# A change to a kernel

A Trainium2 kernel in raw Bass. Each change is traced through the code before it is run; then its result is given, and at the end why.

## The inputs

From the reference program:

~~~python
D_MODEL = 1024
BATCH = 1
SEQ = 256
DEPTH = 1
D_MIX = D_MODEL
D_ATTN = D_MIX // 2
HEAD_DIM_ATTN = 64
N_HEADS_ATTN = D_ATTN // HEAD_DIM_ATTN
D_MLSTM = D_MIX - D_ATTN
HEAD_DIM_MLSTM = 128
N_HEADS_MLSTM = D_MLSTM // HEAD_DIM_MLSTM
IN_SPLITS = (D_ATTN, 2 * D_ATTN, 3 * D_ATTN, 3 * D_ATTN + D_MLSTM, 3 * D_ATTN + 2 * D_MLSTM,
             3 * D_ATTN + 3 * D_MLSTM, 3 * D_ATTN + 3 * D_MLSTM + N_HEADS_MLSTM)
D_IN = 3 * D_ATTN + 3 * D_MLSTM + 2 * N_HEADS_MLSTM
DILATED_BRANCHES = ((128, 1), (512, 4), (2048, 16))
MAX_WINDOW = 2048
Q_BLOCK = 128
CONV_K = 4
MLSTM_CHUNK = 64
N_EXPERTS = 32
TOP_K = 4
D_FF = D_MODEL
SWIGLU_LIMIT = 7.0
SWIGLU_ALPHA = 1.702
EXPERT_BLOCK = 128
EPS = 1e-6
kernel_name = 'hybrid_dilated_attn_mlstm_moe'
_drawn_inputs = setup_inputs
def setup_inputs(seed: int = 0) -> dict:
    key = jax.random.key(seed)
    ks = jax.random.split(key, 20)
    def nrm(k, shape, scale):
        return scale * jax.random.normal(k, shape, jnp.float32)
    L = DEPTH
    return {
        'x': nrm(ks[0], (BATCH, SEQ, D_MODEL), 1.0),
        'norm1_g': 1.0 + nrm(ks[1], (L, D_MODEL), 0.1),
        'w_in': nrm(ks[2], (L, D_MODEL, D_IN), D_MODEL ** -0.5),
        'q_norm_g': 1.0 + nrm(ks[3], (L, HEAD_DIM_ATTN), 0.1),
        'k_norm_g': 1.0 + nrm(ks[4], (L, HEAD_DIM_ATTN), 0.1),
        'conv_w': nrm(ks[5], (L, CONV_K, D_MLSTM), CONV_K ** -0.5),
        'conv_b': nrm(ks[6], (L, D_MLSTM), 0.02),
        'w_mq': nrm(ks[7], (L, N_HEADS_MLSTM, HEAD_DIM_MLSTM, HEAD_DIM_MLSTM), HEAD_DIM_MLSTM ** -0.5),
        'w_mk': nrm(ks[8], (L, N_HEADS_MLSTM, HEAD_DIM_MLSTM, HEAD_DIM_MLSTM), HEAD_DIM_MLSTM ** -0.5),
        'b_igate': nrm(ks[9], (L, N_HEADS_MLSTM), 0.1),
        'b_fgate': jnp.linspace(3.0, 6.0, N_HEADS_MLSTM)[None, :] + nrm(ks[10], (L, N_HEADS_MLSTM), 0.1),
        'mh_norm_g': 1.0 + nrm(ks[11], (L, N_HEADS_MLSTM, HEAD_DIM_MLSTM), 0.1),
        'w_out': nrm(ks[12], (L, D_MIX, D_MODEL), D_MIX ** -0.5),
        'norm2_g': 1.0 + nrm(ks[13], (L, D_MODEL), 0.1),
        'w_router': nrm(ks[14], (L, D_MODEL, N_EXPERTS), D_MODEL ** -0.5),
        'b_router': nrm(ks[15], (L, N_EXPERTS), 0.01),
        'w_gate_up': nrm(ks[16], (L, N_EXPERTS, D_MODEL, 2 * D_FF), D_MODEL ** -0.5),
        'b_gate_up': nrm(ks[17], (L, N_EXPERTS, 2 * D_FF), 0.02),
        'w_down': nrm(ks[18], (L, N_EXPERTS, D_FF, D_MODEL), D_FF ** -0.5),
        'b_down': nrm(ks[19], (L, N_EXPERTS, D_MODEL), 0.02),
    }
def setup_inputs(seed=0):
    import zlib
    import numpy as np
    out = dict(_drawn_inputs(seed))
    spreads = {}
    factors = {'b_igate': 64.0, 'b_gate_up': 5.54, 'b_down': 6.461}
    for name, (base, spread) in spreads.items():
        noise = np.random.default_rng([zlib.crc32(name.encode()), seed]).standard_normal(out[name].shape)
        drawn = base * np.exp(spread * noise) if base else spread * noise
        out[name] = __import__('jax').numpy.asarray(drawn.astype(out[name].dtype))
    for name, factor in factors.items():
        out[name] = (out[name] * factor).astype(out[name].dtype)
    return out
~~~

## The kernel

This version passes the check below. Parts that the changes do not touch are left out, as marked.

~~~python
from contextlib import ExitStack
import numpy as np
import concourse.bass as bass
from concourse import mybir
F32 = mybir.dt.float32
BF16 = mybir.dt.bfloat16
I32 = mybir.dt.int32
U32 = mybir.dt.uint32
ALU = mybir.AluOpType
ACT = mybir.ActivationFunctionType
AX = mybir.AxisListType
P = 128
SEQ = 256
D = 1024
T = SEQ // P
KD = D // P
HALF = D // 2
BANK = 512
HA, DA = 8, 64
HM, DM = 4, 128
TAPS = 4
NE, TOPK = 32, 4
FF = D
CAP = 64
ACC = (2, 3, 4, 5)
TURN = (0, 1, 6, 7)
RUN = 2
DRUN = 4
GUN = KD // RUN
DN = KD // DRUN
KINDS = GUN + DN
PIECES = 12
PIECE = RUN * 2 * FF
LAP = 2
# ... lines 35 to 37 left out
TINT = (1, 0)
# ... lines 39 to 41 left out
MASKED = -1e30
TAKEN = 1000.0
SW = P + SEQ
# ... lines 45 to 49 left out
def attention_bias():
# ... lines 51 to 56 left out
    bias = np.where(count > 0, np.log(np.maximum(count, 1)), MASKED)[:, None, :] - slopes[None, :, None] * dist[:, None, :]
    return np.where(count[:, None, :] > 0, bias, MASKED).astype(np.float32)
def tint(n):
    return TINT[(n - 1) % LAP]
LOAD_ORDER = [(n, k) for n in range(NE - 2) for k in range(KINDS)] + [(n, k) for n in (NE - 2, NE - 1) for k in range(GUN)] \
    + [(n, GUN + c) for n in (NE - 2, NE - 1) for c in range(DN)]
TURN_OF = {nk: i for i, nk in enumerate(LOAD_ORDER)}
def piece_of(n, k):
    return TURN_OF[n, k] % PIECES
# ... lines 66 to 72 stand in the diff
def layer_kernel(nc, x, norm1_g, w_in, q_norm_g, k_norm_g, conv_w, conv_b, w_mq, w_mk, b_igate, b_fgate,
                 mh_norm_g, w_out, norm2_g, w_router, b_router, w_gate_up, b_gate_up, w_down, b_down,
                 attn_bias, out):
    with ExitStack() as ctx:
        def sb(name, shape, dt=F32):
            return ctx.enter_context(nc.sbuf_tensor(name, shape, dt))
        def sem(name):
            return ctx.enter_context(nc.semaphore(name))
# ... lines 81 to 83 left out
        def down_piece(s):
            return ring[:, s * PIECE:(s + 1) * PIECE].rearrange("p (k n) -> p k n", k=DRUN)
        win = ring[:, 0:4 * PIECE].rearrange("p (b k n) -> p b k n", b=WINS, k=KD)
        wout = [ring[:, s * PIECE:(s + 1) * PIECE].rearrange("p (k n) -> p k n", k=4) for s in (8, 10)]
        half = 4 * PIECE
        place = [half]
        def in_second_half(words):
            at = place[0]
# ... lines 92 to 109 left out
        xres = sb("xres", [P, T, D])
# ... lines 111 to 119 left out
        ht = ring[:, 11 * PIECE:11 * PIECE + KD * SEQ].rearrange("p (k n) -> p k n", k=KD)
        mix_flat = ring[:, 11 * PIECE + KD * SEQ:12 * PIECE]
        mix_t = mix_flat.rearrange("p (k n) -> p k n", k=KD)
# ... lines 123 to 130 left out
        last_t = xe_flat[:, :]
# ... lines 132 to 135 left out
        brow = sb("brow", [P, len(TINT), BANK])
# ... lines 137 to 145 left out
        part_t = gate_buf[:, T * TOPK * NE:T * TOPK * NE + T * P].rearrange("p (t n) -> p t n", t=T)
        sig_buf = sb("sig_g", [P, BANK])
        sig_g = sig_buf[:, :]
        rows_a = sig_buf[0:HM, 0:SEQ]
        squares = sig_buf[:, :]
        up_buf = sb("up_c", [P, BANK])
        up_c = up_buf[:, :]
        wr = up_buf[:, 0:KD * NE].rearrange("p (k n) -> p k n", k=KD)
        br = up_buf[:, KD * NE:KD * NE + NE]
        eps = sb("eps", [P, 1])
        qkg = sb("qkg", [P, 2])
        ident = sb("ident", [P, P])
        ones = sb("ones", [P, P])
        before = s_sb[:, 0, 0:P]
# ... lines 160 to 163 left out
        g2_run = sb("g2_run", [P, KD])
        fold = sb("fold", [P, NE])
        ss1 = sb("ss1", [P, T])
        rs1 = sb("rs1", [P, T])
        small = pickg[:, :, :].rearrange("p t n -> p (t n)")
        ssqk, rsqk = (small[:, i * 2 * T * HA:(i + 1) * 2 * T * HA].rearrange("p (s t h) -> p s t h", s=2, t=T) for i in range(2))
        mx, nmx, den, rden = (small[:, 64 + i * HA * T:64 + (i + 1) * HA * T].rearrange("p (h t) -> p h t", h=HA) for i in range(4))
# ... lines 171 to 176 stand in the diff
        top_v = sig_buf[:, 2 * T * NE:2 * T * NE + T * 8].rearrange("p (t e) -> p t e", t=T)
        top_i = sb("top_i", [P, T, 8], U32)
        nv0 = sb("nv0", [P, T])
        gate4 = sb("gate4", [P, T, TOPK])
        gsum = sb("gsum", [P, T])
        gate = sb("gate", [P, T, NE])
        pos = sb("pos", [P, T, NE])
# ... lines 184 to 186 left out
        bank = [ctx.enter_context(nc.psum_tensor(f"bank{i}", [P, BANK], F32)) for i in range(8)]
# ... lines 188 to 192 left out
        ld_win = [sem(f"ld_win{b}") for b in range(6)]
        ld_win0b = sem("ld_win0b")
        ld_bias_a = sem("ld_bias_a")
        ld_wm = sem("ld_wm")
# ... lines 197 to 203 stand in the diff
        dve_step = sem("dve_step")
        act_step = sem("act_step")
        x_ms = sem("x_ms")
# ... lines 207 to 261 left out
        m_rs = sem("m_rs")
        m_out = sem("m_out")
        m_turned = sem("m_turned")
# ... lines 265 to 270 stand in the diff
        ss2_sum = sem("ss2_sum")
        wr_ready = sem("wr_ready")
        turned_x0 = sem("turned_x0")
        turned_x1 = sem("turned_x1")
        h2_turned = sem("h2_turned")
        logit_parts = sem("logit_parts")
        part_read = sem("part_read")
        logits = sem("logits")
        top_max = sem("top_max")
        top_ready = sem("top_ready")
# ... lines 281 to 310 left out
        act_turned = sem("act_turned")
        act_t_ready = sem("act_t_ready")
        d_used = sem("d_used")
# ... lines 314 to 320 stand in the diff
        def overflow(eng):
            eng.wait_ge(flag_ready, 1)
            return eng.value_load(flag[0:1, 0:1], min_val=0, max_val=1)
        block = ctx.enter_context(nc.Block())
        @block.sync
        def _(sp):
            def load_gu(e, h, s):
                sp.dma_start(gu_half(s), w_gate_up[0, e, h * RUN * P:(h + 1) * RUN * P, :].rearrange("(p j) n -> p j n", j=RUN))\
# ... lines 329 to 339 stand in the diff
                sp.dma_start(xres[:, t, :], x[0, t * P:(t + 1) * P, :]).then_inc(ld_x[t], 16)
            for k, loaded in ((0, ld_win[0]), (4, ld_win0b)):
                sp.dma_start(win[:, 0, k:k + 4, :], w_in0[:, k:k + 4, 0:HALF]).then_inc(loaded, 16)
# ... lines 343 to 348 left out
            sp.dma_start(vec_r[R_G2:R_G2 + KD, :], norm2_g[0].rearrange("(k n) -> k n", n=P)).then_inc(ld_vec, 16)
# ... lines 350 to 358 left out
            sp.dma_start(wr[:, :, :], w_router[0].rearrange("(k p) n -> p k n", p=P)).then_inc(ld_wr, 16)
# ... lines 360 to 362 left out
            for i in range(2):
                sp.dma_start(wout[i], w_out[0, i * HALF:(i + 1) * HALF].rearrange("(k p) n -> p k n", p=P)).then_inc(ld_wout[i], 16)
# ... lines 365 to 378 left out
            sp.wait_ge(half_mixed, 1)
            load_gu(1, 2, 8)
            sp.wait_ge(m_num, HM)
            load_gu(1, 3, 9)
# ... lines 383 to 389 stand in the diff
            def free_of(base, n, k):
                at = TURN_OF[n, k] - PIECES
                m, was = LOAD_ORDER[at]
                if was >= GUN:
                    return d_used, DN * base + DN * m + was - GUN + 1
                return gu_used, GUN * base + GUN * m + was + 1
            def next_gu(base, far, n):
                sp.wait_ge(brow_used, base + far + n - 1)
                load_brow(far + n, tint(n))
                for h in range(GUN):
                    used, count = free_of(base, n, h)
                    sp.wait_ge(used, count + (GUN if used is gu_used else DN) * far)
                    load_gu(far + n, h, piece_of(n, h))
            def next_d(base, far, n):
# ... lines 404 to 410 stand in the diff
                        next_gu(base, far, n)
                        next_d(base, far, n)
                for n in range(2 + LAP * LAPS, NE - 2):
# ... lines 414 to 421 left out
            with sp.If(more > 0):
                with sp.Fori(1, ROUNDS) as r:
                    base = r * NE
                    sp.wait_ge(d_used, DN * base)
                    for n in range(2):
                        load_brow(n, tint(n))
                        for h in range(GUN):
                            load_gu(n, h, piece_of(n, h))
                        for c in range(DN):
                            load_d(n, c, piece_of(n, GUN + c))
# ... lines 432 to 438 stand in the diff
        @block.gpsimd
        def _(pool):
            pool.memset(ident[:, :], 0.0).then_inc(pool_step, 1)
            pool.memset(ones[:, :], 1.0).then_inc(pool_step, 1)
            pool.iota(slot_i.rearrange("p (d n) -> p d n", d=2), pattern=[[0, 2], [1, CAP]], base=int(TAKEN),
# ... lines 444 to 469 left out
        def _(act_e):
            act = act_e
            act.dma_start(vec_r[R_G1:R_G1 + KD, :], norm1_g[0].rearrange("(k n) -> k n", n=P)).then_inc(ld_g1, 16)
# ... lines 473 to 529 left out
            for h in range(HA + 2):
                if h < HA:
                    act.wait_ge(s_max, h + 1)
                    for t in range(T):
                        lo, hi = (0, P) if t == 0 else (P, SW)
                        act.activation(p_a[:, h % 2, lo:hi], p_a[:, h % 2, lo:hi], ACT.Exp, bias=nmx[:, h, t:t + 1],
                                       accum_out=den[:, h, t:t + 1]).then_inc(s_exp, 1)
# ... lines 537 to 540 left out
                if h >= 2 and h % 2 == 0 and h <= 8:
                    n = h // 2 - 1
                    act.wait_ge(z_fill, n + 1)
                    if n < 2:
                        act.activation(vm[:, n, :, 0:DM], bank[n][:, :].rearrange("p (h n) -> p h n", h=HM),
                                       ACT.Copy).then_inc(fill_read, 1)
                    else:
                        act.activation(om[:, n - 2, :], bank[n - 2][:, :], ACT.Copy).then_inc(fill_read, 1)
                if h == 1:
                    act.wait_ge(cols_ready, 1)
                    act.activation(em[:, :, :], acol[:, 1], ACT.Exp).then_inc(em_ready, 1)
                if h == 2:
                    for m in range(HM):
                        act.wait_ge(m_arg, m + 1)
                        act.activation(e_m[:, m, :], e_m[:, m, :], ACT.Exp, scale=-1.0).then_inc(m_exp, 1)
                if h in (3, 4):
                    dst = (qm_t, km_t)[h - 3]
                    for i in range(2):
                        act.wait_ge(qkm, 2 * (h - 3) + i + 1)
                        act.activation(dst[:, 2 * i:2 * i + 2, :], bank[6 + i][:, :].rearrange("p (h n) -> p h n", h=2),
                                       ACT.Copy).then_inc(qkm_read, 1)
            for h in range(HM):
                act.wait_ge(den_read, T * HM)
                for t in range(T):
                    src = bank[6 * t + h // 2][:, (h % 2) * SEQ:(h % 2) * SEQ + DM]
                    if h + t:
                        act.wait_ge(m_ss, 2 * h + t)
                    act.activation(squares[:, 0:DM], src, ACT.Square, accum_out=ssm[:, t, h:h + 1]).then_inc(m_ss, 1)
            act.wait_ge(m_ms, 1)
            act.activation(rsm[:, :, :], ssm[:, :, :], ACT.Ln, scale=1.0 / DM, bias=eps[:, 0:1]).then_inc(act_step, 1)
            act.wait_ge(act_step, 6)
            act.activation(rsm[:, :, :], rsm[:, :, :], ACT.Exp, scale=-0.5).then_inc(m_rs, 1)
# ... lines 573 to 575 left out
            for h in range(HM):
                act.wait_ge(m_turned, h + 1)
                act.activation(mix_t[:, 4 + h, :], bank[TURN[h]][:, 0:SEQ], ACT.Copy,
                               scale=vec[:, R_MH + h:R_MH + h + 1]).then_inc(mix_m, 1)
            def square_x(t, c):
                act.wait_ge(x1_ready, 2 * t + c + 1)
                if t + c:
                    act.wait_ge(x1_ss, 2 * t + c)
                else:
# ... lines 585 to 610 stand in the diff
                               accum_out=gsum[:, t:t + 1]).then_inc(top_exp, 1)
            def gathered_rows(n, dst):
                act.wait_ge(gathered, n + 1)
                act.activation(dst, bank[7][:, :], ACT.Copy).then_inc(xr_ready, 1)
            act.preload_act_table_set("sigmoid_and_others")
            act.wait_ge(gathered_q0, 1)
            act.activation(up_c[:, 0:SEQ], bank[ROWS_AT[0]][:, 0:SEQ], ACT.Copy).then_inc(xr_ready, 1)
            act.wait_ge(gate_turned, 1)
            act.activation(gate_t, bank[6][:, 0:P], ACT.Copy).then_inc(bank6_read, 1)
            def slots(n, u, src):
                act.wait_ge(slots_turned, n + 1)
                act.activation(s_sb[:, u, :], src[:, 0:SEQ], ACT.Copy).then_inc(slots_ready, 1)
            def sigmoid(n):
                act.wait_ge(gate_cut, n + 1)
                act.activation(sig_g, gate_c, ACT.Sigmoid, scale=ALPHA).then_inc(sig_ready, 1)
            def turned(n, dst, src):
                act.wait_ge(act_turned, n + 1)
                act.activation(dst, src[:, :], ACT.Copy).then_inc(act_t_ready, 1)
            def down(n, src=bank[6]):
                act.wait_ge(d_used, DN * n + DN)
                act.wait_ge(y_spread, n + 1)
                act.activation(y_sb, src[:, :], ACT.Copy).then_inc(bank6_read, 1)
# ... lines 633 to 638 left out
            def experts(base):
# ... lines 640 to 651 left out
                slots(base + n + 1, tint(n + 1), bank[7])
                turned(base + n + 1, last_t, bank[7])
                down(base + n)
                down(base + n + 1, bank[0])
            experts(0)
            more = overflow(act)
            with act.If(more > 0):
# ... lines 659 to 667 stand in the diff
            def step(ins):
                steps[0] += 1
                ins.then_inc(dve_step, 1)
            def settle():
                dve.wait_ge(dve_step, steps[0])
            dve.memset(eps[:, :], EPS).then_inc(dve_consts, 1)
            dve.wait_ge(consts, 1)
            dve.tensor_reduce(fold[:, :], ident[:, :].rearrange("p (g e) -> p e g", e=NE), AX.X, ALU.add).then_inc(dve_consts, 1)
            for t in range(T):
                dve.wait_ge(x_rs, t + 1)
                dve.tensor_scalar(hn[:, t, :], xres[:, t, :], rs1[:, t:t + 1], None, ALU.mult).then_inc(x_norm, 1)
            dve.wait_ge(g1_turned, 1)
            dve.tensor_copy(vec[:, R_G1:R_G1 + KD], bank[0][:, 0:KD]).then_inc(g1_ready, 1)
            dve.wait_ge(g1_ready, 1)
            for t in range(T):
                for i in range(2):
                    dve.wait_ge(x_turned, 2 * t + i + 1)
                    dve.tensor_tensor(ht[:, 4 * i:4 * i + 4, t * P:(t + 1) * P],
                                      bank[4 + 2 * t + i][:, :].rearrange("p (k n) -> p k n", k=4),
                                      vec[:, R_G1 + 4 * i:R_G1 + 4 * i + 4].unsqueeze(2).broadcast_to([P, 4, P]),
                                      ALU.mult).then_inc(h_ready, 1)
            for s in range(2):
                for t in range(T):
                    dve.wait_ge(qk_sq, 2 * s + t + 1)
                    dve.tensor_reduce(ssqk[:, s, t, :], sq[:, t, :].rearrange("p (h n) -> p h n", h=HA), AX.X,
                                      ALU.add).then_inc(qk_ms, 1)
                if s == 0:
                    continue
                for s2 in range(2):
                    dve.wait_ge(qk_rs, s2 + 1)
                    for t in range(T):
                        dve.tensor_tensor(qk_n[:, s2, t, :].rearrange("p (h n) -> p h n", h=HA),
                                          bank[2 * s2 + t][:, :].rearrange("p (h n) -> p h n", h=HA),
                                          rsqk[:, s2, t, :].unsqueeze(2).broadcast_to([P, HA, DA]),
                                          ALU.mult).then_inc(qk_norm, 1)
# ... lines 703 to 743 left out
            def softmax(h):
# ... lines 745 to 749 left out
                for t in range(T):
                    lo, hi = (0, P) if t == 0 else (P, SW)
# ... lines 752 to 756 left out
            def normalise(h):
# ... lines 758 to 760 left out
                for t in range(T):
                    lo, hi = (0, P) if t == 0 else (P, SW)
# ... lines 763 to 775 left out
            for h in range(HA + 1):
                if h < HA:
                    softmax(h)
                if h == 0:
# ... lines 780 to 783 left out
                    dve.tensor_tensor(xc, conv, sig_c, ALU.mult).then_inc(xc_ready, 1)
# ... lines 785 to 792 left out
            for h in range(HM):
                dve.wait_ge(m_num, HM)
                for t in range(T):
                    at = (h % 2) * SEQ + DM
                    dve.tensor_copy(dm[:, t, h:h + 1], bank[6 * t + h // 2][:, at:at + 1]).then_inc(den_read, 1)
# ... lines 798 to 808 left out
            dve.tensor_tensor(ssm[:, :, :], ssm[:, :, :], dm[:, :, :], ALU.mult).then_inc(m_ms, 1)
# ... lines 810 to 813 left out
            for h in range(HM):
                for t in range(T):
                    o = om[:, t, h * DM:(h + 1) * DM]
                    dve.scalar_tensor_tensor(out=o, in0=bank[6 * t + h // 2][:, (h % 2) * SEQ:(h % 2) * SEQ + DM],
                                             scalar=rm[:, t, h:h + 1], in1=o, op0=ALU.mult, op1=ALU.mult).then_inc(m_out, 1)
            def add_x(t, c):
# ... lines 820 to 845 stand in the diff
                                              in1=br, op0=ALU.mult, op1=ALU.add))
                settle()
                dve.max(top_v[:, t, :], lg[:, t, :]).then_inc(top_max, 1)
                dve.wait_ge(top_max, t + 1)
                step(dve.max_index(top_i[:, t, :], top_v[:, t, :], lg[:, t, :]))
                settle()
                step(dve.tensor_tensor(eq[:, t], expert_no[:, :].unsqueeze(1).broadcast_to([P, TOPK, NE]),
# ... lines 853 to 859 stand in the diff
            def take(e):
# ... lines 861 to 871 stand in the diff
            step(dve.tensor_tensor(gate4[:, :, :], gate4[:, :, :], gsum[:, :].unsqueeze(2).broadcast_to([P, T, TOPK]), ALU.mult))
            settle()
            step(dve.tensor_tensor(eqg, eq, gate4[:, :, :].unsqueeze(3).broadcast_to([P, T, TOPK, NE]), ALU.mult))
# ... lines 875 to 877 left out
            dve.tensor_reduce(gate[:, :, :], eqg.rearrange("p t j e -> p t e j"), AX.X, ALU.add).then_inc(gates_ready, 1)
# ... lines 879 to 883 left out
            def expert(e, n, last=False):
# ... lines 885 to 891 left out
                dve.wait_ge(gu_used, GUN * n + GUN)
# ... lines 893 to 896 left out
                dve.scalar_tensor_tensor(out=up_c, in0=up_c, scalar=1.0, in1=gate_c, op0=ALU.add, op1=ALU.mult).then_inc(act_half, 1)
                dve.wait_ge(act_half, n + 1)
                dve.wait_ge(sig_ready, n + 1)
                dve.tensor_tensor(up_c, up_c, sig_g, ALU.mult).then_inc(act_ready, 1)
# ... lines 901 to 914 left out
            def any_left():
# ... lines 916 to 920 left out
                dve.tensor_scalar(flag[:, :], pm1[:, :], TAKEN + CAP, None, ALU.is_ge).then_inc(flag_ready, 1)
            experts(0, any_left)
            more = overflow(dve)
            with dve.If(more > 0):
                with dve.Fori(1, ROUNDS) as r:
                    base = r * NE
                    dve.wait_ge(pickg_ready, base)
                    dve.wait_ge(picked, base)
                    dve.tensor_scalar(pos[:, :, :], pos[:, :, :], -float(CAP), None, ALU.add).then_inc(moved, 1)
                    dve.wait_ge(moved, r)
# ... lines 931 to 939 stand in the diff
                for _ in range(n):
                    pe.matmul(bank[1][:, 0:P], ones[:, :], ident[:, :], start=True, stop=True)
            pe.wait_ge(consts, 1)
            keep_warm(WARM[0])
            for t in range(T):
# ... lines 945 to 950 left out
                if t == 0:
                    pe.wait_ge(ld_g1, 16)
                    pe.transpose(bank[0][:, 0:KD], vec_r[R_G1:R_G1 + KD, :], ident[0:KD, 0:KD]).then_inc(g1_turned, 1)
# ... lines 954 to 960 left out
            for t in range(T):
# ... lines 962 to 967 left out
                project(bank[t], 0, t, range(4, KD)).then_inc(z_q, 1)
# ... lines 969 to 989 left out
            for s in range(2):
                for t in range(T):
                    at = s * SEQ + t * P
# ... lines 993 to 1010 left out
            def score(h):
# ... lines 1012 to 1016 left out
                for t in range(T):
                    lo, hi = (0, P) if t == 0 else (P, SW)
# ... lines 1019 to 1026 left out
            def attend(j):
# ... lines 1028 to 1034 left out
                for r in range(2):
                    at = (2 * j + r) * DA
                    pe.matmul(dst[r * DA:(r + 1) * DA, :], v_a[:, 0, at:at + DA], pt_a[:, r, 0:SEQ], start=True, stop=False,
                              skip_group_check=True)
                for r in range(2):
                    at = (2 * j + r) * DA
# ... lines 1041 to 1062 left out
            def m_sum(h):
# ... lines 1064 to 1066 left out
                at = (h % 2) * SEQ
# ... lines 1068 to 1072 left out
            for h in range(HA + 2):
                if h < HA:
# ... lines 1075 to 1077 left out
                    if h == 0:
                        pe.wait_ge(rows_ready, 1)
                        for s, rows in ((0, rows_i), (1, rows_l)):
                            for t in range(T):
                                at = (s * T + t) * HM
# ... lines 1083 to 1112 left out
                if h in (6, 7):
                    m_score(h - 4)
            for h in range(HM):
                m_sum(h)
# ... lines 1117 to 1123 stand in the diff
            pe.wait_ge(pt_ready, HA)
            for t in range(T):
                for c in range(2):
                    mm = out_half(t, c, range(4))
            mm.then_inc(half_mixed, 1)
            pe.wait_ge(m_out, T * HM)
            for h in range(HM):
                for t in range(T):
                    mm = pe.transpose(bank[TURN[h]][:, t * P:(t + 1) * P], om[:, t, h * DM:(h + 1) * DM], ident[:, :])
                mm.then_inc(m_turned, 1)
            def turn_x(t, i):
                pe.wait_ge(x1_ready, 2 * t + i + 1)
                for k in range(4):
# ... lines 1137 to 1190 stand in the diff
                u = tint(n)
                u_lap = TINT.count(u)
                pe.wait_ge(gu_read, base + LAP * lap + n + 1)
                pe.wait_ge(ld_brow[u], 16 * (TINT_LOADS[u] * round_no + u_lap * lap + tints_before(n)) + 16)
# ... lines 1195 to 1199 left out
            def gather_first():
                for t in range(T):
                    pe.wait_ge((picked_t0, picked)[t], 1)
                    for q in range(2):
                        for c in range(2):
                            at = c * BANK + q * SEQ
# ... lines 1206 to 1216 left out
            def turn_rows(n, src, first=False):
                pe.wait_ge(xr_ready, n + 1)
                runs = src.rearrange("p (q m j) -> p q j m", q=2, j=RUN)
                for b in range(2 * RUN):
                    if first and b == RUN:
# ... lines 1222 to 1232 stand in the diff
                    mm = pe.matmul(bank[ACC[g]][:, :], gate_t[g * NE:(g + 1) * NE, :],
# ... lines 1234 to 1243 stand in the diff
                    if done and c:
                        mm.then_inc(done, 1)
                    mm = pe.matmul(bank[ACC[2 * t + c]][:, :], s_sb[c * CAP:(c + 1) * CAP, u, t * P:(t + 1) * P],
                                   y_sb[c * CAP:(c + 1) * CAP, :], start=False, stop=False, skip_group_check=True)
# ... lines 1248 to 1251 left out
            def turn_gates():
                pe.wait_ge(gates_ready, 1)
                for g in range(2 * T):
                    mm = pe.matmul(bank[6][g * NE:(g + 1) * NE, 0:P], gate[:, g // 2, :], ident[:, :], start=True, stop=True,
                                   skip_group_check=True)
                mm.then_inc(gate_turned, 1)
                pe.wait_ge(pmax_ready, 1)
                pe.transpose(bank[ACC[3]][0:1, 0:P], pmax[:, :], ident[:, :]).then_inc(pmax_turned, 1)
            def gate_up(base, lap, n, round_no, first=False):
                now = base + LAP * lap + n
# ... lines 1262 to 1265 left out
                else:
                    pe.wait_ge(xe_ready, now + 1)
                for k in range(KD):
# ... lines 1269 to 1273 left out
                    if k % RUN == 0:
                        pe.wait_ge(ld_piece[s], 16 * (PIECE_LOADS[s] * round_no + LOADS_A_LAP * lap + loads_before(n, k // RUN)) + 16)
                    for h in range(2):
                        for c in range(2):
                            at = h * FF + c * BANK
# ... lines 1279 to 1282 left out
            def turn_slots(now, dst):
                pe.wait_ge(pickg_ready, now + 1)
# ... lines 1285 to 1287 left out
            def turn_act(now, dst):
                pe.wait_ge(act_ready, now + 1)
                pe.wait_ge(slots_ready, now + 1)
                act_runs = up_c.rearrange("p (m j) -> p j m", j=DRUN)
                for j in range(DRUN):
                    mm = pe.transpose(dst[:, j * P:(j + 1) * P], act_runs[:, j, :], ident[:, :])
                mm.then_inc(act_turned, 1)
            def down(now, lap, n, round_no, turned, dst=bank[6], ks=range(KD)):
                pe.wait_ge(act_t_ready, now + 1)
                for k in ks:
                    s = piece_of(n, GUN + k // DRUN)
# ... lines 1299 to 1306 stand in the diff
                                       start=(k == 0), stop=(k == KD - 1), skip_group_check=True)
                    if k % DRUN == DRUN - 1:
                        mm.then_inc(d_used, 1)
            def expert(base, lap, n, round_no, meanwhile=None):
                now = base + LAP * lap + n
                gate_up(base, lap, n, round_no, meanwhile is not None)
                pe.wait_ge(bank6_read, now + 1)
# ... lines 1314 to 1323 left out
            def last_two(base, round_no):
                n = NE - 2
                now = base + n
                gate_up(base, 0, n, round_no)
                pe.wait_ge(bank6_read, now + 1)
                turn_slots(now, bank[6])
                for t in range(T):
                    spread(now - 1, tint(n - 1), t)
                gather(now + 1)
                turn_act(now, bank[6])
                turn_rows(now + 1, y_sb)
                gate_up(base, 0, n + 1, round_no)
                turn_slots(now + 1, bank[7])
# ... lines 1337 to 1350 stand in the diff
                for n in range(NE - LAST, NE - 2):
# ... lines 1352 to 1357 stand in the diff
            with pe.If(more > 0):
                with pe.Fori(1, ROUNDS) as r:
                    pe.wait_ge(bank6_read, r * NE + 1)
# ... lines 1361 to 1382 left out
~~~

## The check

Each version is built for the chip and then run in the instruction-level simulator with its race detector on. The run must end, and the outputs must be finite and agree with the reference within bounds. A version can fail by a data race, a semaphore race, a deadlock, NaN or inf, wrong values, a read of memory that it has not written, or a refusal by the build. The simulator fills memory that was never written with NaN and refuses most reads of bytes that still belong to an earlier tile.

## Change 1, to the kernel above

~~~diff
--- before.py
+++ after.py
@@ -66,7 +66,6 @@
 def loads_before(n, k):
     return TURN_OF[n, k] // PIECES
 PIECE_LOADS = [len(range(s, KINDS * NE, PIECES)) for s in range(PIECES)]
-END_PARTS = {(NE - 2, 1): (0, 2), (NE - 1, 0): (0, 2), (NE - 1, 1): (0, 2, 3)}
 TINT_LOADS = [sum(tint(n) == u for n in range(NE)) for u in range(len(TINT))]
 def tints_before(n):
     return sum(tint(m) == tint(n) for m in range(n))
@@ -171,6 +170,7 @@
         acol = small[:, 128:128 + 2 * T * HM].rearrange("p (s t h) -> p s t h", s=2, t=T)
         em, dm, rm, ssm, rsm = (small[:, 144 + i * T * HM:144 + (i + 1) * T * HM].rearrange("p (t h) -> p t h", t=T) for i in range(5))
         ss2h = sb("ss2h", [P, T, 2])
+        ss2q = sb("ss2q", [P, 3])
         ss2 = sb("ss2", [P, T])
         rs2 = sb("rs2", [P, T])
         lg, mask = (sig_buf[:, i * T * NE:(i + 1) * T * NE].rearrange("p (t e) -> p t e", t=T) for i in range(2))
@@ -197,7 +197,7 @@
         ld_wout = [sem(f"ld_wout{i}") for i in range(2)]
         ld_bdn = sem("ld_bdn")
         ld_piece = [sem(f"ld_piece{s}") for s in range(PIECES)]
-        ld_end = {(n, c, lo): sem(f"ld_end_{n}_{c}_{lo}") for (n, c), cuts in END_PARTS.items() for lo in cuts[1:]}
+        ld_last = sem("ld_last")
         ld_brow = [sem(f"ld_brow{i}") for i in range(len(TINT))]
         pool_step = sem("pool_step")
         consts = sem("consts")
@@ -265,6 +265,7 @@
         mix_m = sem("mix_m")
         half_mixed = sem("half_mixed")
         mixed = sem("mixed")
+        x1_split = sem("x1_split")
         x1_ready = sem("x1_ready")
         x1_ss = sem("x1_ss")
         x1_rs = sem("x1_rs")
@@ -314,7 +315,6 @@
         y_spread = sem("y_spread")
         acc_final = sem("acc_final")
         x_final = sem("x_final")
-        x_copied = sem("x_copied")
         stored = sem("stored")
         w_in0 = w_in[0].rearrange("(k p) n -> p k n", p=P)
         BLOCKS = [0, HALF, 3 * HALF, 2 * HALF, 4 * HALF, 5 * HALF]
@@ -329,11 +329,13 @@
                     .then_inc(ld_piece[s], 16)
             def load_brow(e, u):
                 sp.dma_start(brow[0:97:32, u, :], b_gate_up[0, e, :].rearrange("(i n) -> i n", n=BANK)).then_inc(ld_brow[u], 16)
-            def load_d(e, c, s, cuts=(0,)):
+            def load_d(e, c, s, halves=False):
                 rows = w_down[0, e, c * DRUN * P:(c + 1) * DRUN * P, :].rearrange("(p j) n -> p j n", j=DRUN)
-                for lo, hi in zip(cuts, cuts[1:] + (DRUN,)):
-                    loaded = ld_end[e, c, lo] if lo else ld_piece[s]
-                    sp.dma_start(down_piece(s)[:, lo:hi, :], rows[:, lo:hi, :]).then_inc(loaded, 16)
+                if halves:
+                    sp.dma_start(down_piece(s)[:, 0:DRUN // 2, :], rows[:, 0:DRUN // 2, :]).then_inc(ld_piece[s], 16)
+                    sp.dma_start(down_piece(s)[:, DRUN // 2:DRUN, :], rows[:, DRUN // 2:DRUN, :]).then_inc(ld_last, 16)
+                else:
+                    sp.dma_start(down_piece(s), rows).then_inc(ld_piece[s], 16)
             def load_win(b):
                 sp.dma_start(win[:, b % WINS, :, :], w_in0[:, :, BLOCKS[b]:BLOCKS[b] + HALF]).then_inc(ld_win[b], 16)
             for t in range(T):
@@ -383,7 +385,7 @@
             sp.wait_ge(mix_m, HM)
             for g in range(2 * T):
                 sp.dma_start(bdn[g * NE:(g + 1) * NE, :], b_down[0, :, (g % 2) * BANK:(g % 2 + 1) * BANK]).then_inc(ld_bdn, 16)
-            sp.wait_ge(mixed, 4)
+            sp.wait_ge(mixed, 5)
             load_d(1, 0, 10)
             sp.wait_ge(logit_parts, T)
             load_d(1, 1, 11)
@@ -404,7 +406,7 @@
                 for c in range(DN):
                     used, count = free_of(base, n, GUN + c)
                     sp.wait_ge(used, count + (GUN if used is gu_used else DN) * far)
-                    load_d(far + n, c, piece_of(n, GUN + c), END_PARTS.get((n, c), (0,)))
+                    load_d(far + n, c, piece_of(n, GUN + c), n == NE - 1 and c == DN - 1)
             def weights(base):
                 with sp.Fori(0, LAP * LAPS, LAP) as far:
                     for n in range(2, 2 + LAP):
@@ -432,7 +434,7 @@
                     weights(base)
             for t in range(T):
                 for c in range(2):
-                    sp.wait_ge((x_final, x_copied)[c], t + 1)
+                    sp.wait_ge(x_final, 2 * t + c + 1)
                     sp.dma_start(out[0, t * P:(t + 1) * P, c * BANK:(c + 1) * BANK],
                                  xres[:, t, c * BANK:(c + 1) * BANK]).then_inc(stored, 16)
             sp.wait_ge(stored, 16 * 2 * T)
@@ -585,26 +587,40 @@
                     act.wait_ge(m_ss, T * HM)
                 act.activation(squares, xres[:, t, c * BANK:(c + 1) * BANK], ACT.Square,
                                accum_out=ss2h[:, t, c:c + 1]).then_inc(x1_ss, 1)
-            def rms_x(t):
-                act.wait_ge(ss2_sum, t + 1)
-                act.activation(rs2[:, t:t + 1], ss2[:, t:t + 1], ACT.Ln, scale=1.0 / D, bias=eps[:, 0:1]).then_inc(act_step, 1)
-                act.wait_ge(act_step, 7 + t)
-                act.activation(rs2[:, t:t + 1], rs2[:, t:t + 1], ACT.Exp, scale=-0.5).then_inc(x1_rs, 1)
+            def square_quarter(q):
+                act.wait_ge(x1_ready, 4 + q)
+                act.wait_ge(x1_ss, 3 + q)
+                act.activation(squares[:, 0:SEQ], xres[:, 1, BANK + q * SEQ:BANK + (q + 1) * SEQ], ACT.Square,
+                               accum_out=ss2q[:, q:q + 1]).then_inc(x1_ss, 1)
             square_x(0, 0)
             square_x(0, 1)
-            rms_x(0)
+            act.wait_ge(ss2_sum, 1)
+            act.activation(rs2[:, 0:1], ss2[:, 0:1], ACT.Ln, scale=1.0 / D, bias=eps[:, 0:1]).then_inc(act_step, 1)
+            act.wait_ge(act_step, 7)
+            act.activation(rs2[:, 0:1], rs2[:, 0:1], ACT.Exp, scale=-0.5).then_inc(x1_rs, 1)
             for i in range(2):
                 act.wait_ge(h2_turned, i + 1)
                 act.activation(ht[:, 4 * i:4 * i + 4, 0:P], bank[i][:, :].rearrange("p (k n) -> p k n", k=4),
                                ACT.Copy).then_inc(turned_x0, 1)
-            def part_copy(t):
-                act.wait_ge(logit_parts, t + 1)
-                act.activation(part_t[:, t, :], bank[ACC[t]][:, 0:P], ACT.Copy).then_inc(part_read, 1)
             square_x(1, 0)
-            part_copy(0)
-            square_x(1, 1)
-            rms_x(1)
-            part_copy(1)
+            act.activation(ss2[:, 1:2], ss2h[:, 1, 0:1], ACT.Identity, scale=1.0 / D, bias=eps[:, 0:1])\
+                .wait_op(x1_ss, 3, "sem-ge").then_inc(act_step, 1)
+            act.wait_ge(logit_parts, 1)
+            act.activation(part_t[:, 0, :], bank[ACC[0]][:, 0:P], ACT.Copy).then_inc(part_read, 1)
+            square_quarter(0)
+            act.wait_ge(h2_turned, 3)
+            act.activation(ht[:, 0:4, P:SEQ], bank[6][:, :].rearrange("p (k n) -> p k n", k=4), ACT.Copy).then_inc(turned_x1, 1)
+            act.wait_ge(x1_ss, 4)
+            act.wait_ge(act_step, 8)
+            act.activation(ss2q[:, 2:3], ss2q[:, 0:1], ACT.Identity, scale=1.0 / D, bias=ss2[:, 1:2]).then_inc(act_step, 1)
+            act.wait_ge(h2_turned, 4)
+            act.activation(ht[:, 4:6, P:SEQ], bank[7][:, 0:SEQ].rearrange("p (k n) -> p k n", k=2), ACT.Copy).then_inc(turned_x1, 1)
+            square_quarter(1)
+            act.wait_ge(x1_ss, 5)
+            act.wait_ge(act_step, 9)
+            act.activation(rs2[:, 1:2], ss2q[:, 1:2], ACT.Ln, scale=1.0 / D, bias=ss2q[:, 2:3]).then_inc(act_step, 1)
+            act.wait_ge(act_step, 10)
+            act.activation(rs2[:, 1:2], rs2[:, 1:2], ACT.Exp, scale=-0.5).then_inc(x1_rs, 1)
             for t in range(T):
                 act.wait_ge(top_ready, 1)
                 act.activation(gate4[:, t, :], top_v[:, t, 0:TOPK], ACT.Exp, bias=nv0[:, t:t + 1],
@@ -659,9 +675,6 @@
                 with act.Fori(1, ROUNDS) as r:
                     gathered_rows(r * NE, up_c)
                     experts(r * NE)
-            for t in range(T):
-                act.wait_ge(acc_final, 2 * t + 2)
-                act.activation(xres[:, t, BANK:2 * BANK], bank[ACC[2 * t + 1]][:, :], ACT.Copy).then_inc(x_copied, 1)
         @block.vector
         def _(dve):
             steps = [0]
@@ -820,26 +833,24 @@
                 dve.wait_ge(mixed, 2 * t + c + 1)
                 xs = xres[:, t, c * BANK:(c + 1) * BANK]
                 dve.tensor_tensor(xs, bank[ACC[2 * t + c]][:, :], xs, ALU.add).then_inc(x1_ready, 1)
-            def sum_x(t):
-                dve.wait_ge(x1_ss, 2 * t + 2)
-                dve.tensor_tensor(ss2[:, t:t + 1], ss2h[:, t, 0:1], ss2h[:, t, 1:2], ALU.add).then_inc(ss2_sum, 1)
-            def turned_1(i):
-                dve.wait_ge(h2_turned, 3 + i)
-                dve.tensor_copy(ht[:, 4 * i:4 * i + 4, P:SEQ], bank[6 + i][:, :].rearrange("p (k n) -> p k n", k=4))\
-                    .then_inc(turned_x1, 1)
+            def add_quarter(q, src):
+                dve.wait_ge(mixed, 4 + q)
+                xs = xres[:, 1, BANK + q * SEQ:BANK + (q + 1) * SEQ]
+                dve.tensor_tensor(xs, src[:, 0:SEQ], xs, ALU.add).then_inc(x1_ready, 1)
             dve.wait_ge(ld_wr, 16 * 3)
             dve.tensor_tensor(wr[:, :, :], wr[:, :, :], vec[:, R_G2:R_G2 + KD].unsqueeze(2).broadcast_to([P, KD, NE]),
                               ALU.mult).then_inc(wr_ready, 1)
             add_x(0, 0)
             add_x(0, 1)
-            sum_x(0)
+            last = xres[:, 1, BANK + SEQ:2 * BANK]
+            dve.wait_ge(half_mixed, 1)
+            dve.tensor_tensor(last, bank[ACC[3]][:, SEQ:2 * SEQ], last, ALU.add).then_inc(x1_split, 1)
+            dve.wait_ge(x1_ss, 2)
+            dve.tensor_tensor(ss2[:, 0:1], ss2h[:, 0, 0:1], ss2h[:, 0, 1:2], ALU.add).then_inc(ss2_sum, 1)
             add_x(1, 0)
-            turned_1(0)
-            add_x(1, 1)
-            sum_x(1)
-            turned_1(1)
+            add_quarter(0, bank[ACC[3]])
             dve.engine_nop().then_inc(gu_read, 1)
-            for t in range(T):
+            def route(t):
                 dve.wait_ge(logits, t + 1)
                 dve.wait_ge(x1_rs, t + 1)
                 step(dve.scalar_tensor_tensor(out=lg[:, t, :], in0=bank[ACC[t]][:, SEQ:SEQ + NE], scalar=rs2[:, t:t + 1],
@@ -853,7 +864,6 @@
                                        top_i[:, t, 0:TOPK].unsqueeze(2).broadcast_to([P, TOPK, NE]), ALU.is_equal))
                 settle()
                 dve.tensor_reduce(mask[:, t, :], eq[:, t].rearrange("p j e -> p e j"), AX.X, ALU.add).then_inc(mask_ready, 1)
-            dve.tensor_scalar(nv0[:, :], top_v[:, :, 0], -1.0, None, ALU.mult).then_inc(top_ready, 1)
             def take_half(e, t):
                 return dve.tensor_scalar(pick[:, t, :], slot[:, 0:CAP], pos[:, t, bass.ds(e, 1)], rs2[:, t:t + 1],
                                          ALU.is_equal, ALU.mult)
@@ -861,11 +871,22 @@
                 for t in range(T):
                     ins = take_half(e, t)
                 ins.then_inc(picked, 1)
-            for t in range(T):
+            def first_pick(t):
                 dve.wait_ge(ranks, t + 1)
                 dve.tensor_copy(pos[:, t, :], bank[RANK[t]][:, 0:NE]).then_inc(pos_ready, 1)
                 dve.wait_ge(pos_ready, t + 1)
                 take_half(0, t).then_inc((picked_t0, picked)[t], 1)
+            route(0)
+            dve.wait_ge(x1_split, 1)
+            add_quarter(1, bank[0])
+            dve.wait_ge(logit_parts, 2)
+            dve.tensor_copy(part_t[:, 1, :], bank[ACC[1]][:, 0:P]).then_inc(part_read, 1)
+            dve.wait_ge(h2_turned, 5)
+            dve.tensor_copy(ht[:, 6:KD, P:SEQ], bank[7][:, SEQ:2 * SEQ].rearrange("p (k n) -> p k n", k=2)).then_inc(turned_x1, 1)
+            first_pick(0)
+            route(1)
+            dve.tensor_scalar(nv0[:, :], top_v[:, :, 0], -1.0, None, ALU.mult).then_inc(top_ready, 1)
+            first_pick(1)
             dve.wait_ge(top_exp, T)
             step(dve.reciprocal(gsum[:, :], gsum[:, :]))
             settle()
@@ -931,9 +952,10 @@
                     take(0)
                     experts(base)
             for t in range(T):
-                dve.wait_ge(acc_final, 2 * t + 1)
-                xs = xres[:, t, 0:BANK]
-                dve.tensor_tensor(xs, bank[ACC[2 * t]][:, :], xs, ALU.add).then_inc(x_final, 1)
+                for c in range(2):
+                    dve.wait_ge(acc_final, 2 * t + c + 1)
+                    xs = xres[:, t, c * BANK:(c + 1) * BANK]
+                    dve.tensor_tensor(xs, bank[ACC[2 * t + c]][:, :], xs, ALU.add).then_inc(x_final, 1)
         @block.tensor
         def _(pe):
             def keep_warm(n):
@@ -1117,7 +1139,13 @@
             def out_half(t, c, ks):
                 for k in ks:
                     mm = pe.matmul(bank[ACC[2 * t + c]][:, :], mix_t[:, k, t * P:(t + 1) * P], wout[k // 4][:, k % 4, c * BANK:(c + 1) * BANK],
-                                   start=(k == 0), stop=(k == KD - 1))
+                                   start=(k == 0), stop=(k == KD - 1 or 2 * t + c == 3), skip_group_check=True)
+                return mm
+            def out_quarter(q, ks):
+                at = BANK + q * SEQ
+                for k in ks:
+                    mm = pe.matmul((bank[ACC[3]], bank[0])[q][:, 0:SEQ], mix_t[:, k, P:2 * P], wout[1][:, k % 4, at:at + SEQ],
+                                   start=(q == 1 and k == 4), stop=(k == KD - 1), skip_group_check=True)
                 return mm
             pe.wait_ge(ld_wout[0], 16)
             pe.wait_ge(mix_a, 4)
@@ -1137,54 +1165,67 @@
                     c = 4 * i + k
                     mm = pe.transpose(bank[6 * t + i][:, k * P:(k + 1) * P], xres[:, t, c * P:(c + 1) * P], ident[:, :])
                 mm.then_inc(h2_turned, 1)
-            def logit_part(t, half):
-                if t == 0 and half == 0:
+            def turn_quarter(q):
+                pe.wait_ge(x1_ready, 4 + q)
+                for c in (4 + 2 * q, 5 + 2 * q):
+                    mm = pe.transpose(bank[7][:, (c - 4) * P:(c - 3) * P], xres[:, 1, c * P:(c + 1) * P], ident[:, :])
+                mm.then_inc(h2_turned, 1)
+            def logit_part(t, ks, turned):
+                if t == 0 and turned == 1:
                     pe.wait_ge(wr_ready, 1)
                     pe.wait_ge(x1_ready, 2)
-                pe.wait_ge((turned_x0, turned_x1)[t], half + 1)
-                for g in range(4):
-                    k = 4 * half + g
+                pe.wait_ge((turned_x0, turned_x1)[t], turned)
+                for k in ks:
+                    g = k % 4
                     mm = pe.matmul(bank[ACC[t]][g * NE:(g + 1) * NE, 0:P], wr[:, k, :], ht[:, k, t * P:(t + 1) * P],
-                                   start=(half == 0), stop=(half == 1), skip_group_check=True)
-                if half:
+                                   start=(k < 4), stop=(k >= 4 or (t == 1 and k >= 2)), skip_group_check=True)
+                if turned == 2:
                     mm.then_inc(logit_parts, 1)
             def fold_parts(t):
                 pe.wait_ge(part_read, t + 1)
                 if t == 0:
                     pe.wait_ge(dve_consts, 2)
-                pe.matmul(bank[ACC[t]][:, SEQ:SEQ + NE], part_t[:, t, :], fold[:, :], start=True, stop=True).then_inc(logits, 1)
-            def tint_first(h):
-                if h == 0:
+                return pe.matmul(bank[ACC[t]][:, SEQ:SEQ + NE], part_t[:, t, :], fold[:, :], start=True, stop=(t == 0),
+                                 skip_group_check=True)
+            def tint_first(i):
+                if i == 0:
                     pe.wait_ge(ld_brow[tint(0)], 16)
-                for c in range(2):
-                    i = 2 * h + c
-                    mm = pe.matmul(bank[h][c * CAP:(c + 1) * CAP, :], ones[32 * i:32 * i + 1, 0:CAP],
-                                   brow[32 * i:32 * i + 1, tint(0), :], start=True, stop=False, skip_group_check=True)
-                if h:
+                h, c = i // 2, i % 2
+                mm = pe.matmul(bank[h][c * CAP:(c + 1) * CAP, :], ones[32 * i:32 * i + 1, 0:CAP],
+                               brow[32 * i:32 * i + 1, tint(0), :], start=True, stop=False, skip_group_check=True)
+                if i == 3:
                     mm.then_inc(brow_used, 1)
             pe.wait_ge(mix_m, HM)
             pe.wait_ge(ld_wout[1], 16)
             out_half(0, 0, range(4, KD)).then_inc(mixed, 1)
             out_half(0, 1, range(4, KD)).then_inc(mixed, 1)
             turn_x(0, 0)
-            out_half(1, 0, range(4, KD)).then_inc(mixed, 1)
+            out_half(1, 0, range(4, 6))
             turn_x(0, 1)
-            out_half(1, 1, range(4, 6))
+            out_half(1, 0, range(6, KD)).then_inc(mixed, 1)
+            logit_part(0, range(4), 1)
+            logit_part(0, range(4, KD), 2)
+            pe.wait_ge(x1_split, 1)
+            out_quarter(0, range(4, KD)).then_inc(mixed, 1)
             turn_x(1, 0)
-            out_half(1, 1, range(6, KD)).then_inc(mixed, 1)
-            logit_part(0, 0)
-            logit_part(0, 1)
-            logit_part(1, 0)
-            turn_x(1, 1)
-            fold_parts(0)
-            tint_first(0)
-            logit_part(1, 1)
-            tint_first(1)
-            fold_parts(1)
+            out_quarter(1, range(4, 6))
+            turn_quarter(0)
+            fold_parts(0).then_inc(logits, 1)
+            out_quarter(1, range(6, KD)).then_inc(mixed, 1)
+            logit_part(1, range(4), 1)
+            logit_part(1, range(4, 6), 2)
+            turn_quarter(1)
             pe.wait_ge(mask_ready, 1)
             pe.matmul(bank[RANK[0]][:, 0:NE], before, mask[:, 0, :], start=True, stop=True).then_inc(ranks, 1)
+            fold_parts(1)
+            pe.wait_ge(turned_x1, 3)
+            for k in (6, 7):
+                mm = pe.matmul(bank[ACC[1]][:, SEQ:SEQ + NE], ht[:, k, P:SEQ], wr[:, k, :], start=False, stop=(k == KD - 1),
+                               skip_group_check=True)
+            mm.then_inc(logits, 1)
             pe.matmul(bank[RANK[1]][:, 0:NE], ones[:, :], mask[:, 0, :], start=True, stop=False)
-            pe.matmul(bank[ACC[3]][:, 0:SEQ], ones[:, :], xres[:, 0, 0:SEQ], start=True, stop=True)
+            tint_first(0)
+            tint_first(1)
             pe.wait_ge(mask_ready, 2)
             pe.matmul(bank[RANK[1]][:, 0:NE], before, mask[:, 1, :], start=False, stop=True).then_inc(ranks, 1)
             def tinted(base, lap, n, round_no):
@@ -1222,11 +1263,13 @@
                         pe.wait_ge(xr_other, 1)
                     mm = pe.transpose(bank[7][:, b * P:(b + 1) * P], runs[:, b // RUN, b % RUN, :], ident[:, :])
                 mm.then_inc(xr_turned, 1)
+                if first:
+                    tint_first(3)
             def start_sum(t):
                 if t == 0:
                     pe.wait_ge(ld_bdn, 16 * 2 * T)
                     pe.wait_ge(bank6_read, 1)
-                    pe.wait_ge(x1_ready, 4)
+                    pe.wait_ge(x1_ready, 5)
                     pe.wait_ge(top_max, T)
                     pe.wait_ge(flag_ready, 1)
                 for g in (2 * t, 2 * t + 1):
@@ -1234,10 +1277,6 @@
                                    bdn[g * NE:(g + 1) * NE, :], start=True, stop=False, skip_group_check=True)
                 if t == T - 1:
                     mm.then_inc(y_spread, 1)
-            def add_residual():
-                for t in range(T):
-                    pe.matmul(bank[ACC[2 * t + 1]][:, :], ident[:, :], xres[:, t, BANK:2 * BANK], start=False, stop=False,
-                              skip_group_check=True)
             def spread(n, u, t, done=None):
                 pe.wait_ge(bank6_read, n + 2)
                 for c in range(2):
@@ -1299,8 +1338,8 @@
                     w = down_piece(s)
                     if k % DRUN == 0:
                         pe.wait_ge(ld_piece[s], 16 * (PIECE_LOADS[s] * round_no + LOADS_A_LAP * lap + loads_before(n, GUN + k // DRUN)) + 16)
-                    elif (n, k // DRUN, k % DRUN) in ld_end:
-                        pe.wait_ge(ld_end[n, k // DRUN, k % DRUN], 16 * round_no + 16)
+                    if n == NE - 1 and k == KD - DRUN // 2:
+                        pe.wait_ge(ld_last, 16 * round_no + 16)
                     at = (k % DRUN) * P + (k // DRUN) * CAP
                     for c in range(2):
                         mm = pe.matmul(dst[c * CAP:(c + 1) * CAP, :], turned[:, at:at + CAP], w[:, k % DRUN, c * BANK:(c + 1) * BANK],
@@ -1337,14 +1376,12 @@
                 down(now, 0, n, round_no, act_t, ks=range(DRUN))
                 turn_act(now + 1, bank[7])
                 down(now, 0, n, round_no, act_t, ks=range(DRUN, KD))
-                down(now + 1, 0, n + 1, round_no, last_t, bank[0], range(DRUN // 2))
+                down(now + 1, 0, n + 1, round_no, last_t, bank[0], range(DRUN))
                 for t in range(T):
                     spread(now, tint(n), t)
-                down(now + 1, 0, n + 1, round_no, last_t, bank[0], range(DRUN // 2, KD))
+                down(now + 1, 0, n + 1, round_no, last_t, bank[0], range(DRUN, KD))
             def experts(base, round_no, meanwhile=None):
                 expert(base, 0, 0, round_no, meanwhile)
-                if meanwhile:
-                    add_residual()
                 with pe.Fori(0, LAPS) as lap:
                     for n in range(1, 1 + LAP):
                         expert(base, lap, n, round_no)
@@ -1352,6 +1389,7 @@
                     expert(base, 0, n, round_no)
                 last_two(base, round_no)
             gather_first()
+            tint_first(2)
             turn_rows(0, up_c, first=True)
             experts(0, 0, start_sum)
             more = overflow(pe)
~~~

### Trace

1. The diff, hunk by hunk.
 - END_PARTS goes; `load_d` gets `halves`, with `ld_last` replacing `ld_end`.
 - `ss2q` [P,3] is added; semaphores `x1_split` and `ld_last` come, `x_copied` goes.
 - sync: the wait on `mixed` becomes 5; the stores wait on `x_final` 2t+c+1.
 - scalar: the t=1 upper half is squared in two quarters through `squares[:, 0:SEQ]`; the partial mean is formed in `ss2[:, 1:2]` and `ss2q`; the bank 6 copy and part of bank 7 move here; the final copies go.
 - vector: `add_quarter`, an early add of `last`, then `route(0)`, `add_quarter(1)`, `first_pick(0)`, `route(1)`, `first_pick(1)`; the final adds cover both halves.
 - tensor: `out_quarter` (bank ACC[3]=5 and bank 0), `turn_quarter` (bank 7), split logit parts, `fold_parts(1)` plus two full matmuls, `tint_first` by index, `add_residual` removed.

2. Weight loads. Only (NE-1, DN-1) is cut, both halves issued together: the first increments `ld_piece[s]`, the second `ld_last`. The consumer waits on `ld_last` at k = KD - DRUN//2 = 6, with 16*round_no+16; k=4 waits on the piece. One load per round, value 16 on round 0. `next_d` issues with n = 31 from lines left out, and the later rounds likewise, so nothing printed contradicts it.

3. Residual. Before, odd halves came from `add_residual` and an ACT copy. Now DVE adds bank[ACC[2t+c]] to xres for all four, after `acc_final` 2t+c+1, and `x_final` counts 1..4. The store waits 2t+c+1. These agree.

4. Output projection. `half_mixed` fires after the k=0..3 matmuls on bank 5. DVE then reads bank 5 columns 256..511 into `last` and increments `x1_split`. PE waits `x1_split` 1 before `out_quarter(0)` adds to bank 5 columns 0..255 without start; the bits there are set, so it accumulates. Does `out_quarter(1)` into bank 0 meet ACT's read of bank 0? `logit_part(0, range(4), 1)` waits `turned_x0` 1 earlier on PE, so that read is finished. Its k=4 matmul starts the group. `mixed` counts 1, 2, 3, then 4 and 5; `add_quarter(q)` waits 4+q. Closed.

5. Counts on `x1_ready`: adds give 1, 2, 3, then quarter 0 gives 4 and quarter 1 gives 5. `square_quarter(q)` and `turn_quarter(q)` wait 4+q; `start_sum` waits 5. `x1_ss`: 1, 2, 3, 4, 5, and the waits of 3, 4 and 5 fit. `act_step`: 6 before, then 7 for rs2[0] Ln, 8 for ss2[1], 9 for ss2q[2], 10 for rs2[1] Ln; the waits 7, 8, 9, 10 fit.

6. `turned_x1` has two incrementing engines: ACT gives 1 and 2, DVE gives 3. DVE needs `h2_turned` 5, which `turn_quarter(1)` gives after PE waited `turned_x1` 2. So 3 cannot come out of turn. `part_read`: ACT gives 1; DVE gives 2 after `logit_parts` 2, issued by PE after `fold_parts(0)` has waited for 1. Ordered too. In bank 7, `turn_quarter(1)` writes only after ACT's read of columns 0..255, by the same wait of 2.

7. Can bank 0 take `tint_first(0)` early? DVE's read in `add_quarter(1)` precedes `x1_ready` 5, and PE waits for 5 in `turn_quarter(1)`. Closed. The RANK banks are in lines left out, so a conflict there cannot be decided.

8. The scratch behind the squares is next. The printed names: `squares = sig_buf[:, :]`; `lg, mask = (sig_buf[:, i * T * NE:...`, so lg is words 0..63 and mask 64..127; `top_v` is words 128..143. `squares[:, 0:SEQ]` is words 0..255, covering all three. Does ACT finish every square before DVE writes lg?

9. In the old order DVE ran `sum_x(1)`, which waits `x1_ss` 4, ahead of the first lg write. That block is removed. The new DVE waits for `x1_ss` only at 2, and then `route(0)` waits `logits` 1 and `x1_rs` 1.
 - `x1_rs` 1 comes from ACT after `square_x(0, 1)`, before `square_x(1, 0)`.
 - `logits` 1 comes from `fold_parts(0)`, which waits `part_read` 1. ACT gives that after `square_x(1, 0)` in its order but before `square_quarter(0)`.
 So nothing printed in that chain orders `square_quarter(0)`, which waits `x1_ready` 4, against the write of `lg[:, 0, :]` in words 0..31. PE's own wait on `x1_ready` 4 in `turn_quarter(0)` orders PE after the DVE add, not after ACT. Both engines may write words 0..31 together.

10. The second quarter is worse. `square_quarter(1)` waits `x1_ready` 5, incremented by `add_quarter(1)`, which DVE issues after all of `route(0)`. By then mask[:, 0, :] sits in words 64..95 and top_v[:, 0, :] in 128..135. ACT writes words 0..255 over both.
 PE reads `mask[:, 0, :]` for RANK[0] after `turn_quarter(1)` (`x1_ready` 5) and `mask_ready` 1, and again for RANK[1]. Neither wait concerns ACT's square, and ACT waits for neither `ranks` nor anything after those reads. The write and the reads are therefore unordered. Could an ACT wait just before close it? The preceding copy waits `h2_turned` 4, given by `turn_quarter(0)`, before the rank matmul. It does not.
 `nv0` later reads `top_v[:, :, 0]` for t=0, and the gate exponentials read the whole top_v row, so squares would also stand in for the maxima.

11. Could a left-out line give sig_buf other words or add a wait? The definitions of `squares`, `lg`, `mask` and `top_v` are all printed, and the DVE and ACT sequences around them are in the hunks. The engines run independently and only semaphores order them, as the Trainium skill's architecture overview states.

12. Weighing: the missing order between the ACT squares and the DVE/PE users of sig_buf holds on every schedule, and the first instance (`square_quarter(0)` against lg) arises before any output exists. The clobbered mask and top_v would also make values wrong, but the race detector meets the unordered accesses first. The forecast is a data race on sig_buf.

Verdict before the run: it fails with a data race (chance of passing: 4 in 100).

### Result

The version failed with a data race.

~~~text
RaceCondition: Single-core race (core 0)
WRITE(sig_g) without proper synchronization with prior op WRITE(sig_g) which is Activation instruction #92, but this WRITE is only synchronized with Activation instructions through #91.
Prior Instruction I-762 : ACT Activation wait:S[x1_ss]>=3 out=[dt.float32@sig_g_set:[[512, 128], [1, 256]], dt.float32@ss2q_set:[[3, 128], [1, 1]]] in=[dt.float32@xres_set+1536:[[2048, 128], [1, 256]], 0, 1, 0] func=ActivationFunctionType.Square  update:S[x1_ss]++1
Current Instruction I-1267 : DVE TensorScalarPtr wait:S[x1_rs]>=1 out=[dt.float32@sig_g_set:[[512, 128], [1, 32]]] in=[dt.float32@bank2_set+256:[[512, 128], [1, 32]], dt.float32@rs2_set:[[2, 128], [1, 1]], dt.float32@up_c_set+256:[[512, 128], [1, 32]]] op0=AluOpType.mult reverse0=False op1=AluOpType.add reverse1=False apply_transpose=False is_tensor_scalar_addr=False is_scalar_tensor_tensor=True is_tensor_tensor_scan=False negate_second_output=False  update:S[dve_step]++1
~~~

## Trying a fix

Steps 9 and 10 found it: Activation #92 is `square_quarter(0)`, and I-1267 is `route(0)` writing `lg`. Same slip elsewhere: `logit_parts` 2 releases `load_d(1, 1, 11)`, though the matmuls for k=6,7 still read `ht` in ring slot 11; `logits` 2 follows them.

~~~diff
--- before.py
+++ after.py
@@ -388,5 +388,5 @@
             sp.wait_ge(mixed, 5)
             load_d(1, 0, 10)
-            sp.wait_ge(logit_parts, T)
+            sp.wait_ge(logits, T)
             load_d(1, 1, 11)
             def free_of(base, n, k):
@@ -591,5 +591,5 @@
                 act.wait_ge(x1_ready, 4 + q)
                 act.wait_ge(x1_ss, 3 + q)
-                act.activation(squares[:, 0:SEQ], xres[:, 1, BANK + q * SEQ:BANK + (q + 1) * SEQ], ACT.Square,
+                act.activation(squares[:, SEQ:2 * SEQ], xres[:, 1, BANK + q * SEQ:BANK + (q + 1) * SEQ], ACT.Square,
                                accum_out=ss2q[:, q:q + 1]).then_inc(x1_ss, 1)
             square_x(0, 0)
~~~

The quarter squares move to words 256..511, clear of `lg`, `mask` and `top_v` in words 0..143; `square_x(1, 0)` still precedes `part_read` 1. The load into slot 11 now waits for the last `ht` read, and `logits` reaches exactly 2 without needing that load. No space is added. The remaining risk is a left-out alias or the choice of RANK banks, which the first race may have hidden. Chance of passing: 83 in 100.

The patched version passed the check.

The run confirms that the two hunks together pass the check; neither was run alone, and the patched version was not run on a chip. Moving the squares to words 256..511 cures the named race. That the early load over `ht` was a second fault rests on the printed lines, not on a message.

## Why change 1 failed

Scratch that two engines share needs a semaphore path from its last dump to its next user; by the skill's architecture page only semaphores order engines. Before the change the wait of `sum_x(1)` gave that path, and `logit_parts` 2 followed the last read of `ht`.

A chip would compute wrong values: `square_quarter(1)` always follows `route(0)` and precedes `nv0`, so squares replace `top_v[:, 0, :]`.

The trace in hindsight. The forecast was right, and by the true cause. Step 9 decided it: it saw that the `x1_ss` 4 wait of `sum_x(1)` was gone and followed `logits` back to a point before `square_quarter(0)`.

One false detail, step 10: the gate exponentials "read the whole top_v row". They read `top_v[:, t, 0:TOPK]`, four of eight words; the conclusion stands, because words 128..135 are all overwritten.

The clobber of `mask` and `top_v` in step 10 is not named by the message; the patched version lacks it. Step 2 looked only at the weight loads' counts, so the early `load_d(1, 1, 11)` over `ht` went unseen. The trace left open the RANK banks in step 7 and the lines for n = 31 in step 2; the patched version keeps both unchanged.

To carry over. When a change splits or delays an engine's work that dumps into shared scratch, or removes a wait that covered it, check every other user of those words. Between two engines, semaphores must order each dump against each use, and no dump may fall between the write of a value and its last read, unless the dump goes to other words. Check likewise any load whose release semaphore now fires before the last read of the bytes it overwrites.
